# A change to a kernel

A Trainium2 kernel in Tile. Each change is traced through the code before it is run; then its result is given, and at the end why.

## The inputs

From the reference program:

~~~python
D_MODEL = 1024
BATCH = 1
SEQ = 1024
DEPTH = 2
D_MIX = D_MODEL
A_WIDTH = D_MIX // 2
A_GROUPS = 8
A_GDIM = A_WIDTH // A_GROUPS
CHUNK = 128
B_HEADS = 8
HEAD_DIM = (D_MIX - A_WIDTH) // B_HEADS
B_WIDTH = B_HEADS * HEAD_DIM
IDX_HEADS = 8
IDX_DIM = HEAD_DIM
TOPK_MAX = 256
Q_BLOCK = 128
ROPE_THETA = 10000.0
LN_EPS = 1e-5
ALPHA = (2.0 * DEPTH) ** 0.25
BETA = (8.0 * DEPTH) ** -0.25
SPLITS = (A_WIDTH, A_WIDTH, A_WIDTH, B_WIDTH, HEAD_DIM, HEAD_DIM, B_WIDTH,
          IDX_HEADS * IDX_DIM, IDX_DIM, IDX_HEADS)
D_IN = sum(SPLITS)
SPLIT_POINTS = tuple(int(p) for p in np.cumsum(SPLITS)[:-1])
kernel_name = "hymba_gmlp_dsa_deepnorm_adaln"
_drawn_inputs = setup_inputs
def setup_inputs(seed: int = 0) -> dict:
    key = jax.random.key(seed)
    ks = jax.random.split(key, 14)
    f32 = jnp.float32
    x = jax.random.normal(ks[0], (BATCH, SEQ, D_MODEL), f32)
    c = jax.random.normal(ks[1], (BATCH, D_MODEL), f32)
    offs = jax.random.randint(ks[2], (BATCH, 1), 0, 1024, dtype=jnp.int32)
    positions = (offs + jnp.arange(SEQ, dtype=jnp.int32)[None, :]).astype(jnp.int32)
    w_ada = 0.5 * D_MODEL ** -0.5 * jax.random.normal(ks[3], (DEPTH, D_MODEL, 3 * D_MODEL), f32)
    gate_one = jnp.concatenate([jnp.zeros((2 * D_MODEL,), f32), jnp.ones((D_MODEL,), f32)])
    b_ada = gate_one[None] + 0.02 * jax.random.normal(ks[4], (DEPTH, 3 * D_MODEL), f32)
    w_in = D_MODEL ** -0.5 * jax.random.normal(ks[5], (DEPTH, D_MODEL, D_IN), f32)
    v_norm_g = 1.0 + 0.02 * jax.random.normal(ks[6], (DEPTH, A_WIDTH), f32)
    v_norm_b = 0.02 * jax.random.normal(ks[7], (DEPTH, A_WIDTH), f32)
    w_spatial = CHUNK ** -0.5 * jax.random.normal(ks[8], (DEPTH, A_GROUPS, CHUNK, CHUNK), f32)
    b_spatial = 1.0 + 0.02 * jax.random.normal(ks[9], (DEPTH, A_GROUPS, CHUNK), f32)
    xavier = math.sqrt(2.0 / (D_MIX + D_MODEL))
    w_out = BETA * xavier * jax.random.normal(ks[10], (DEPTH, D_MIX, D_MODEL), f32)
    ln_g = 1.0 + 0.02 * jax.random.normal(ks[11], (DEPTH, D_MODEL), f32)
    ln_b = 0.02 * jax.random.normal(ks[12], (DEPTH, D_MODEL), f32)
    return {"x": x, "c": c, "positions": positions, "w_ada": w_ada, "b_ada": b_ada,
            "w_in": w_in, "v_norm_g": v_norm_g, "v_norm_b": v_norm_b,
            "w_spatial": w_spatial, "b_spatial": b_spatial, "w_out": w_out,
            "ln_g": ln_g, "ln_b": ln_b}
def setup_inputs(seed=0):
    import zlib
    import numpy as np
    out = dict(_drawn_inputs(seed))
    spreads = {}
    factors = {'v_norm_g': 26.204, 'v_norm_b': 27.34, 'b_spatial': 8.0}
    for name, (base, spread) in spreads.items():
        noise = np.random.default_rng([zlib.crc32(name.encode()), seed]).standard_normal(out[name].shape)
        drawn = base * np.exp(spread * noise) if base else spread * noise
        out[name] = __import__('jax').numpy.asarray(drawn.astype(out[name].dtype))
    for name, factor in factors.items():
        out[name] = (out[name] * factor).astype(out[name].dtype)
    return out
~~~

## The kernel

This version passes the check below. Parts that the changes do not touch are left out, as marked.

~~~python
import math
from contextlib import ExitStack
import concourse.bass as bass
import concourse.tile as tile
from concourse import mybir
from concourse.masks import make_identity
F32 = mybir.dt.float32
F32R = mybir.dt.float32r
BF16 = mybir.dt.bfloat16
F16 = mybir.dt.float16
I32 = mybir.dt.int32
I8 = mybir.dt.int8
AF = mybir.ActivationFunctionType
ALU = mybir.AluOpType
PSUM = bass.MemoryType.PSUM
P = 128
D = 1024
S = 1024
DEPTH = 2
NK = D // P
NB = S // P
HALF = 512
TOP = 256
EPS = 1e-5
ALPHA = (2.0 * DEPTH) ** 0.25
SCALE = 64 ** -0.5
NEG = -3.0e38
MAGIC = 12582912.0
TWO_PI = 2.0 * math.pi
C_U, C_V, C_ZA, C_Q, C_K, C_ZB, C_QI, C_KI = 0, 512, 1024, 1536, 2048, 2176, 2688, 3200
D_IN = 3272
def two_pi_parts():
    parts, rest = [], TWO_PI
    for _ in range(4):
        e = math.floor(math.log2(rest)) - 7
        p = math.floor(rest / 2.0 ** e) * 2.0 ** e
        parts.append(p)
        rest -= p
    parts.append(rest)
    return parts
class Trunk:
    BUFS = dict(h=16, ya=4, wr=2, w=6, r=6, kd=2, vv=1, q=2, ga=6, gb=3, gc=4)
    PBUFS = dict(acc=2, s=2, pt=3, o=1)
    ACT_BLOCKS = (6, 7)
    PACE = 1.0
    def __init__(self, ctx, tc, a):
        self.tc, self.nc, self.a = tc, tc.nc, a
        self.sb = ctx.enter_context(tc.tile_pool(name="sb", bufs=1))
        self.ps = ctx.enter_context(tc.tile_pool(name="ps", bufs=1, space=PSUM))
        self.cnt = 0
    def t(self, tag, shape, dt=F32, bufs=1):
        self.cnt += 1
        return self.sb.tile(list(shape), dt, tag=tag, bufs=bufs, name=f"{tag}_{self.cnt}")
    def u(self, tag, shape=(P, D), dt=F32):
        return self.t(tag, shape, dt, self.BUFS[tag])
    def g(self, tag, shape=(P, 512), dt=F32):
        return self.t(tag, shape, dt, self.BUFS[tag])
    def p(self, tag, shape=(P, 512), dt=F32):
        self.cnt += 1
        return self.ps.tile(list(shape), dt, tag=tag, bufs=self.PBUFS[tag], name=f"p{tag}_{self.cnt}")
    def col(self, tag, bufs=8, w=1, dt=F32):
        return self.t(tag, (P, w), dt, bufs)
    def copy(self, dst, src):
        self.nc.sync.dma_start(dst.bitcast(F32), src.bitcast(F32))
    def consts(self):
        nc, a = self.nc, self.a
        self.cond = self.col("cond", 1, NK)
        cT = self.col("cT", 1, NK)
        nc.sync.dma_start(cT, a["c"].rearrange("o (k p) -> p (o k)", p=P), allow_slow_non_contiguous=True)
        nc.scalar.activation(self.cond, cT, AF.Silu)
        self.invf = self.col("invf", 1)
        nc.sync.dma_start(self.invf, a["inv_freq"])
        self.ident = self.t("ident", [P, P])
        make_identity(nc, self.ident)
        self.mhalf = self.col("mhalf", 1)
        nc.gpsimd.memset(self.mhalf, -0.5)
        self.ones = self.col("ones", 1)
        nc.gpsimd.memset(self.ones, 1.0)
        self.mask3 = self.t("mask3", [P, 3 * P])
        nc.gpsimd.memset(self.mask3[:, 0:2 * P], 0.0)
        nc.gpsimd.memset(self.mask3[:, 2 * P:], NEG)
        nc.gpsimd.affine_select(out=self.mask3[:, P:2 * P], in_=self.mask3[:, P:2 * P],
                                compare_op=ALU.is_ge, fill=NEG, base=0,
                                pattern=[[-1, P]], channel_multiplier=1)
        dram = lambda name, shape, dt=F32: self.tc.dram_tile(list(shape), dt, name=name)
        self.cs_dram = dram("cs_tab", [2, P, S])
        self.q_dram = [[dram(f"q{l}{w}", [4, 8, 32, S], F32R) for w in range(2)] for l in range(DEPTH)]
        self.zs_dram = [dram(f"zs{l}", [4, P, S]) for l in range(DEPTH)]
        self.ya_dram = [dram(f"ya{l}", [4, P, S]) for l in range(DEPTH)]
        self.r_dram = [dram(f"r{l}", [S, D]) for l in range(DEPTH)]
        self.gate_dram = [dram(f"gate{l}", [1, D]) for l in range(DEPTH)]
        self.x1_dram = dram("x1", [S, D])
# ... lines 93 to 104 left out
        self.sin, self.cos = self.u("r"), self.u("r")
        nc.scalar.activation(self.sin, ang, AF.Sin)
        nc.scalar.activation(self.cos, ang, AF.Sin, scale=0.5)
        nc.vector.tensor_tensor(self.cos, self.cos, self.cos, op=ALU.mult)
# ... lines 109 to 111 left out
    def reload_tables(self):
        self.cos, self.sin = self.u("r"), self.u("r")
        self.nc.sync.dma_start(self.cos, self.cs_dram[0])
        self.nc.sync.dma_start(self.sin, self.cs_dram[1])
    def ada_begin(self, l):
        self.mod[l] = self.col("modT", 2, 2 * NK)
        bT = self.col("badaT", 2, 2 * NK)
        self.nc.sync.dma_start(bT, self.a["b_ada"][l, 0:2 * D].rearrange("(k p) -> p k", p=P), allow_slow_non_contiguous=True)
        self.nc.vector.tensor_scalar(bT[:, NK:], bT[:, NK:], 1.0, None, op0=ALU.add)
        self.bT = bT
    def ada_load(self, l, grp, k, tag="r"):
        w = self.u(tag)
        self.nc.sync.dma_start(w, self.a["w_ada"][l, k * P:(k + 1) * P, grp * D:(grp + 1) * D])
        return w
    def ada_sum(self, l, grp, eng, tag="r"):
        nc = self.nc
        acc = self.u("r")
# ... lines 129 to 156 left out
        yield
    def ada_pe(self, l, grp):
        nc = self.nc
        acc = [self.p("acc") for _ in range(2)]
# ... lines 161 to 168 left out
        for c in range(2):
            nc.scalar.activation(row[:, c * 512:(c + 1) * 512], acc[c][:1], AF.Copy)
            for j in range(c * 4, c * 4 + 4):
                nc.tensor.transpose(pt[:, j:j + 1], row[0:1, j * P:(j + 1) * P], self.ident[0:1, 0:1])
        js = slice(grp * NK, (grp + 1) * NK)
        nc.vector.tensor_tensor(self.mod[l][:, js], pt[:, :NK], self.bT[:, js], op=ALU.add)
        yield
    def ln_stats(self, src, n=D):
        nc = self.nc
        ch = n // 512
        st = self.t("bn", (P, 2, 6), bufs=4)
        for c in range(ch):
            nc.vector.bn_stats(st[:, c, :], src[:, c * 512:(c + 1) * 512])
        mv = self.col("mv", 4, 2)
        nc.vector.bn_aggr(mv, st[:, :ch, :])
        rs = self.col("rs", 4)
        nc.vector.tensor_scalar(rs, mv[:, 1:2], EPS, None, op0=ALU.add)
        nc.gpsimd.tensor_tensor(rs, rs, self.mhalf, op=ALU.pow)
        return mv, rs
    def norm(self, dst, src, mv, rs):
        self.nc.vector.tensor_scalar(dst, src, mv[:, 0:1], rs[:, 0:1], op0=ALU.subtract, op1=ALU.mult)
    def ln_row(self, x):
        mv, rs = self.ln_stats(x)
        self.norm(x, x, mv, rs)
        return x
    def hT_block(self, l, b, n, lo_eng, tags=("pt", "pt")):
        nc = self.nc
        half, c0 = b // 4, (b % 4) * P
        if b % 4 == 0:
            self.hh[half] = [self.u("h", (P, 2, HALF), F32R) for _ in range(4)]
            self.hl[half] = [self.u("h", (P, 2, HALF), F32R) for _ in range(4)]
        mod = self.mod[l]
        for kk in range(2):
            h = self.g("gc", (P, 4, P))
            pt = self.p(tags[kk])
            for k in range(4):
                kf = kk * 4 + k
                nc.tensor.transpose(pt[:, k * P:(k + 1) * P], n[:, kf * P:(kf + 1) * P], self.ident)
            for k in range(4):
                kf = kk * 4 + k
                nc.scalar.activation(h[:, k, :], pt[:, k * P:(k + 1) * P], AF.Identity,
                                     bias=mod[:, kf:kf + 1], scale=mod[:, NK + kf:NK + kf + 1])
                if kf % 2:
                    hv = h[:, k - 1:k + 1, :]
                    hh = self.hh[half][kf // 2][:, :, c0:c0 + P]
                    nc.vector.tensor_copy(hh, hv)
                    lo_eng.tensor_tensor(self.hl[half][kf // 2][:, :, c0:c0 + P], hv, hh.bitcast(F32), op=ALU.subtract)
    def load_row(self, src, b, tag="r"):
        x = self.u(tag)
        self.nc.sync.dma_start(x, src[b * P:(b + 1) * P, :])
        return x
    def split(self, hi, lo, src):
        self.nc.scalar.activation(hi, src, AF.Copy)
        self.nc.gpsimd.tensor_tensor(lo, src, hi.bitcast(F32), op=ALU.subtract)
    def load_pair(self, l, c0, rope, tag="w"):
        nc, w_in = self.nc, self.a["w_in"]
        raws = []
        for kk in range(2):
            raw = self.u("wr", (P, 4, 256))
            nc.sync.dma_start(raw, w_in[l, kk * 512:(kk + 1) * 512, c0:c0 + 256].rearrange("(k p) c -> p k c", p=P))
            raws.append(raw)
        hi, lo = [None] * 2, [None] * 2
        for j in range(2):
            hi[j] = self.u(tag, (P, NK, P), F32R)
            lo[j] = self.u(tag, (P, NK, P), F32R)
            for kk in range(2):
                raw = raws[kk]
                ks = slice(kk * 4, kk * 4 + 4)
                if rope:
                    rv = raw.rearrange("p k (h two d) -> p k h two d", h=4, two=2)[:, :, :, j, :]
                    self.split(hi[j][:, ks, :].rearrange("p k (h d) -> p k h d", h=4),
                               lo[j][:, ks, :].rearrange("p k (h d) -> p k h d", h=4), rv)
                else:
                    self.split(hi[j][:, ks, :], lo[j][:, ks, :], raw[:, :, j * P:(j + 1) * P])
        return hi, lo
    def load_kv(self, l):
        nc, w_in = self.nc, self.a["w_in"]
        r1 = self.u("wr", (P, NK, P))
        nc.sync.dma_start(r1, w_in[l, :, C_K:C_K + 128].rearrange("(k p) c -> p k c", p=P))
        r2 = self.u("wr", (P, NK, 72))
        nc.sync.dma_start(r2, w_in[l, :, C_KI:C_KI + 72].rearrange("(k p) c -> p k c", p=P))
        hi = [self.u("w", (P, NK, P), F32R) for _ in range(2)]
        lo = [self.u("w", (P, NK, P), F32R) for _ in range(2)]
        for j, d0, d1, src in ((0, 0, 32, r1[:, :, 0:32]), (0, 32, 64, r2[:, :, 0:32]), (0, 64, 128, r1[:, :, 64:128]),
                               (1, 0, 32, r1[:, :, 32:64]), (1, 32, 64, r2[:, :, 32:64]), (1, 64, 72, r2[:, :, 64:72])):
            self.split(hi[j][:, :, d0:d1], lo[j][:, :, d0:d1], src)
        return hi, lo
    def project(self, hi, lo, half, m=P, t0=0, tn=HALF):
        nc = self.nc
        acc = self.p("acc")
        for k in range(NK):
            hh, hl = self.hh[half][k // 2], self.hl[half][k // 2]
            for i, (w, h) in enumerate(((hi, hh), (hi, hl), (lo, hh))):
                nc.tensor.matmul(acc[:m, :tn], w[:, k, :m], h[:, k % 2, t0:t0 + tn],
                                 start=(k == 0 and i == 0), stop=(k == NK - 1 and i == 2))
        return acc
    def rope(self, pa, pb, m, t0, tn):
        nc = self.nc
        cos, sin = self.cos[:m, t0:t0 + tn], self.sin[:m, t0:t0 + tn]
        sa, sb_, o1, t1, o2, t2 = (self.g("ga")[:m, :tn] for _ in range(6))
        nc.scalar.activation(sa, pa[:m, :tn], AF.Copy)
        nc.scalar.activation(sb_, pb[:m, :tn], AF.Copy)
        nc.vector.tensor_tensor(o1, sa, cos, op=ALU.mult)
        nc.vector.tensor_tensor(t1, sb_, sin, op=ALU.mult)
        nc.vector.tensor_tensor(o1, o1, t1, op=ALU.subtract)
        nc.gpsimd.tensor_tensor(o2, sb_, cos, op=ALU.mult)
        nc.gpsimd.tensor_tensor(t2, sa, sin, op=ALU.mult)
        nc.gpsimd.tensor_tensor(o2, o2, t2, op=ALU.add)
        out = []
        for o, h in ((o1, t1), (o2, t2)):
            nc.scalar.activation(h.bitcast(F32R), o, AF.Copy)
            nc.gpsimd.tensor_tensor(o.bitcast(F32R), o, h, op=ALU.subtract)
            out.append((h, o))
        return out
    def kv(self, l, wts):
        nc = self.nc
        hi, lo = wts
        self.KD = [self.u("kd", dt=F32R) for _ in range(2)]
        self.KI = [self.u("r", dt=F32R) for _ in range(2)]
        self.V = self.u("vv", (P, NB, P), F32R)
        self.wi = self.t("wi", (P, NB, 8), bufs=2)
        for half in range(2):
            t0 = half * HALF
            pa = self.project(hi[0], lo[0], half)
            pb = self.project(hi[1], lo[1], half, m=72)
            vt = self.g("gc")
            nc.scalar.activation(vt[64:128], pa[64:128], AF.Copy)
            wt = self.g("gc")
            nc.scalar.activation(wt[64:72], pb[64:72], AF.Copy)
            o = self.rope(pa, pb, 64, t0, HALF)
            for hf in range(2):
                for w, src in enumerate(o[hf]):
                    for dup in range(2):
                        q0 = dup * 64 + hf * 32
                        self.copy(self.KI[w][q0:q0 + 32, t0:t0 + HALF], src[32:64])
                        self.copy(self.KD[w][q0:q0 + 32, t0:t0 + HALF], src[0:32])
            pt = self.p("pt")
            for b in range(4):
                nc.tensor.transpose(pt[:, b * 72:b * 72 + 64], vt[64:128, b * P:(b + 1) * P], self.ident[64:128, 64:128])
                nc.tensor.transpose(pt[:, b * 72 + 64:b * 72 + 72], wt[64:72, b * P:(b + 1) * P], self.ident[64:72, 64:72])
            pv = pt[:, :288].rearrange("p (b c) -> p b c", b=4)
            bs = slice(half * 4, half * 4 + 4)
            nc.scalar.activation(self.V[:, bs, 0:64], pv[:, :, 0:64], AF.Copy)
            nc.vector.tensor_tensor(self.V[:, bs, 64:128], pv[:, :, 0:64], self.V[:, bs, 0:64].bitcast(F32), op=ALU.subtract)
            nc.vector.tensor_scalar(self.wi[:, bs, :], pv[:, :, 64:72], float(8 ** -0.5), None, op0=ALU.mult)
            yield
    def queries(self, l, which, pair, wts):
        hi, lo = wts
        for half in range(2):
            h0, tn = (256, 256) if (which == 1 and half == 0) else (0, HALF)
            t0 = half * HALF + h0
            pa = self.project(hi[0], lo[0], half, t0=h0, tn=tn)
            pb = self.project(hi[1], lo[1], half, t0=h0, tn=tn)
            o = self.rope(pa, pb, P, t0, tn)
            for hf in range(2):
                for w, src in enumerate(o[hf]):
                    dst = self.q_dram[l][which][w * 2 + hf, pair * 4:pair * 4 + 4, :, t0:t0 + tn]
                    self.copy(dst.rearrange("h d t -> (h d) t"), src)
            yield
    def load_q(self, l, which, i):
        q = self.u("q", (P, 8, P), F32R)
        for s in range(4):
            self.copy(q[s * 32:(s + 1) * 32],
                      self.q_dram[l][which][s, :, :, i * P:(i + 1) * P].rearrange("h d t -> d h t"))
        return q
    def v_path(self, l, pr, wts):
        hi, lo = wts
        for j in range(2):
            self.ya.append(self.u("ya"))
            for half in range(2):
                acc = self.project(hi[j], lo[j], half)
                self.nc.scalar.activation(self.ya[pr * 2 + j][:, half * HALF:(half + 1) * HALF], acc, AF.Copy)
                yield
    def sgu_mm(self, vn):
        mx = self.p("o")
        for g in range(8):
            self.nc.tensor.matmul(mx[(g % 2) * 64:(g % 2) * 64 + 64, (g // 2) * P:(g // 2) * P + P],
                                  vn[:, g * 64:(g + 1) * 64], self.wsp[:, g, :], start=True, stop=True)
        return mx
    def sgu_setup(self, l):
        nc, a = self.nc, self.a
        raw = self.u("wr", (P, 8, P))
        nc.sync.dma_start(raw, a["w_spatial"][l].rearrange("g t s -> t g s"))
        nc.gpsimd.affine_select(out=raw, in_=raw, compare_op=ALU.is_ge, fill=0.0, base=0,
                                pattern=[[0, 8], [-1, P]], channel_multiplier=1)
        self.wsp = self.u("q", (P, 8, P))
        for hh in range(2):
            pt = self.p("pt")
            for g in range(4):
                nc.tensor.transpose(pt[:, g * P:(g + 1) * P], raw[:, hh * 4 + g, :], self.ident)
            nc.scalar.activation(self.wsp[:, hh * 4:hh * 4 + 4, :], pt.rearrange("p (g t) -> p g t", g=4), AF.Copy)
        self.vg = self.col("vg", 1, 4)
        nc.sync.dma_start(self.vg, a["v_norm_g"][l].rearrange("(j p) -> p j", p=P), allow_slow_non_contiguous=True)
        vb = self.g("gc")
        nc.sync.dma_start(vb, a["v_norm_b"][l].partition_broadcast(P))
        self.bsum = self.t("bsum", [P, 4, P])
        for g in range(2):
            nc.sync.dma_start(self.bsum[g * 64:(g + 1) * 64], a["b_spatial"][l].rearrange("(j g) t -> g j t", g=2)[g].partition_broadcast(64))
        mx = self.sgu_mm(vb)
        nc.vector.tensor_tensor(self.bsum, mx.rearrange("p (j t) -> p j t", j=4), self.bsum, op=ALU.add)
    def sgu(self, l):
        nc = self.nc
        for c in range(NB):
            cs = slice(c * P, (c + 1) * P)
            pt = self.p("pt")
            for j in range(4):
                nc.tensor.transpose(pt[:, j * P:(j + 1) * P], self.ya[j][:, cs], self.ident)
            mv, rs = self.ln_stats(pt, 512)
            vn = self.g("gc")
            self.norm(vn, pt, mv, rs)
            mx = self.sgu_mm(vn)
            for j in range(4):
                nc.vector.scalar_tensor_tensor(self.ya[j][:, cs], mx[:, j * P:(j + 1) * P], self.vg[:, j:j + 1],
                                               self.bsum[:, j, :], op0=ALU.mult, op1=ALU.add)
            yield
    def u_za(self, l, which, pr, wts):
        nc = self.nc
        hi, lo = wts
        for j in range(2):
            for half in range(2):
# ... lines 389 to 392 left out
                else:
                    g = self.g("gc")
                    nc.scalar.activation(g, acc, AF.Silu)
                    nc.gpsimd.tensor_tensor(y, y, g, op=ALU.mult)
                    nc.sync.dma_start(self.ya_dram[l][pr * 2 + j, :, half * HALF:(half + 1) * HALF], y)
                yield
    def zb(self, l, pr, wts):
        nc = self.nc
        hi, lo = wts
        for j in range(2):
            for half in range(2):
                acc = self.project(hi[j], lo[j], half)
                g = self.g("gc")
                nc.scalar.activation(g, acc, AF.Silu)
                nc.sync.dma_start(self.zs_dram[l][pr * 2 + j, :, half * HALF:(half + 1) * HALF], g)
                yield
    def chunks(self, i):
        n = max((i + 1) * P, 256)
        return [(0, n)] if n <= 512 else [(0, n // 2), (n // 2, n // 2)]
    SC_PS = ("s", "pt", "s", "pt", "pt")
    SC_R = ("gb", "gc")
    def scores(self, l, i):
        nc = self.nc
        n = (i + 1) * P
        q = self.load_q(l, 1, i)
        sc = self.t(f"sc{i}", [P, n])
        for c0, w in self.chunks(i):
            for h in range(8):
                self.scn += 1
                pl = self.p(self.SC_PS[self.scn % len(self.SC_PS)])
                for x in range(2):
                    nc.tensor.matmul(pl[:, :w], q[:, h, :], self.KI[x][:, c0:c0 + w], start=(x == 0), stop=(x == 1))
                r = self.g(self.SC_R[self.scn % len(self.SC_R)])
                nc.scalar.activation(r[:, :w], pl[:, :w], AF.Relu, scale=SCALE)
                wsc = self.wi[:, i, h:h + 1]
                if h == 0:
                    nc.vector.tensor_scalar(sc[:, c0:c0 + w], r[:, :w], wsc, 0.0, op0=ALU.mult, op1=ALU.add)
                else:
                    nc.vector.scalar_tensor_tensor(sc[:, c0:c0 + w], r[:, :w], wsc, sc[:, c0:c0 + w], op0=ALU.mult, op1=ALU.add)
        nc.vector.tensor_tensor(sc[:, i * P:n], sc[:, i * P:n], self.mask3[:, P:2 * P], op=ALU.add)
        return sc
    def count(self, sc, n, thr, op):
        j = self.t("junkd", [P, S], I8)
        cnt = self.col("cnt", 10)
        self.nc.vector.tensor_scalar(j[:, :n], sc, thr, None, op0=op, op1=ALU.add, accum_out=cnt)
        return cnt
    def int_tile(self):
        return self.col("bi", 18, 1, I32)
    def select(self, sc, i, on_act):
        nc = self.nc
        n = (i + 1) * P
        cnt = self.count(sc, n, 0.0, ALU.is_ge)
        m = self.int_tile()
        nc.vector.tensor_scalar(m, cnt, float(TOP), -1.0, op0=ALU.is_lt, op1=ALU.mult)
        f = self.int_tile()
        nc.vector.tensor_scalar(f, m, 1 << 30, -(1 << 31) if on_act else 0, op0=ALU.bitwise_xor, op1=ALU.bitwise_xor)
        yield
        for b in range(30, -1, -1):
            if on_act:
                j = self.t("junka", [P, S], I8)
                cnt = self.col("cnt", 10)
                nc.scalar.activation(j[:, :n], sc, AF.Sign, bias=f.bitcast(F32), accum_out=cnt)
                lim = float(2 * TOP - 1 - n)
            else:
                cnt = self.count(sc, n, f.bitcast(F32), ALU.is_ge)
                lim = float(TOP)
            dec = self.int_tile()
            nc.vector.tensor_scalar(dec, cnt, lim, float(1 << b), op0=ALU.is_lt, op1=ALU.mult)
            f2 = self.int_tile()
            nc.vector.scalar_tensor_tensor(f2, f, (1 << b) >> 1, dec, op0=ALU.bitwise_xor, op1=ALU.bitwise_xor)
            f = f2
            yield
        if on_act:
            mag, g, up = self.int_tile(), self.int_tile(), self.col("cnt", 10)
            nc.vector.tensor_scalar(mag, f, 0x7FFFFFFF, None, op0=ALU.bitwise_and)
            nc.vector.tensor_scalar(up, mag.bitcast(F32), 1.25 * 2.0 ** -24, 2.0 ** -149, op0=ALU.mult, op1=ALU.max)
            nc.vector.tensor_tensor(g.bitcast(F32), up, f.bitcast(F32), op=ALU.subtract)
            nc.vector.tensor_scalar(f, f, -(1 << 31), None, op0=ALU.bitwise_xor)
            cnt = self.count(sc, n, g.bitcast(F32), ALU.is_ge)
            ok = self.int_tile()
            nc.vector.tensor_scalar(ok, cnt, float(TOP), None, op0=ALU.is_ge)
            nc.vector.copy_predicated(f, ok, g)
            yield
        thr = f.bitcast(F32)
        cge = self.count(sc, n, thr, ALU.is_ge)
        eq = self.g("gb", [P, S], F16)
        ceq = self.col("cnt", 10)
        nc.vector.tensor_scalar(eq[:, :n], sc, thr, None, op0=ALU.is_equal, op1=ALU.add, accum_out=ceq)
        room = self.col("cnt", 10)
        nc.vector.tensor_tensor(room, ceq, cge, op=ALU.subtract)
        nc.vector.tensor_scalar(room, room, float(TOP), None, op0=ALU.add)
        pre = self.g("gb", [P, S], F16)
        nc.vector.tensor_tensor_scan(pre[:, :n], eq[:, :n], eq[:, :n], 0.0, op0=ALU.add, op1=ALU.max)
        nc.vector.scalar_tensor_tensor(eq[:, :n], pre[:, :n], room, eq[:, :n], op0=ALU.is_gt, op1=ALU.mult)
        nc.vector.scalar_tensor_tensor(sc, sc, thr, eq[:, :n], op0=ALU.is_lt, op1=ALU.max)
        nc.gpsimd.tensor_scalar(sc, sc, NEG, 0.0, op0=ALU.mult, op1=ALU.add)
        yield
    def att_begin(self, l, i, mask):
        q = self.load_q(l, 0, i)
        zs = self.g("gb", [P, 4, P])
        self.nc.sync.dma_start(zs, self.zs_dram[l][:, :, i * P:(i + 1) * P].rearrange("j p t -> p j t"))
        y = self.g("gb", [P, 4, P])
        return dict(i=i, mask=mask, q=q, zs=zs, y=y)
    def att_soft(self, A, g):
        nc = self.nc
        i, mask, q = A["i"], A["mask"], A["q"]
        ch = self.chunks(i)
        n = ch[-1][0] + ch[-1][1]
        pr = []
        for h in range(4):
            pm = self.u(self.ptags[self.pcnt % len(self.ptags)])
            self.pcnt += 1
            mx = self.col("mx", 8, 2)
            for ci, (c0, w) in enumerate(ch):
                ps = self.p("s")
                for x in range(2):
                    nc.tensor.matmul(ps[:, :w], q[:, g * 4 + h, :], self.KD[x][:, c0:c0 + w], start=(x == 0), stop=(x == 1))
                nc.vector.tensor_tensor_reduce(pm[:, c0:c0 + w], ps[:, :w], mask[:, c0:c0 + w], scale=1.0, scalar=NEG,
                                               op0=ALU.add, op1=ALU.max, accum_out=mx[:, ci:ci + 1])
            nb = self.col("nb")
            nc.vector.tensor_scalar(nb, mx[:, 0:1], mx[:, len(ch) - 1:len(ch)], -SCALE, op0=ALU.max, op1=ALU.mult)
            den = self.col("den")
            nc.scalar.activation(pm[:, :n], pm[:, :n], AF.Exp, bias=nb, scale=SCALE, accum_out=den)
            rd = self.col("rd")
            nc.vector.reciprocal(rd, den)
            nc.gpsimd.tensor_scalar(pm[:, :n], pm[:, :n], rd, 0.0, op0=ALU.mult, op1=ALU.add)
            pr.append(pm)
        A[g] = pr
    def att_pv(self, A, g):
        nc = self.nc
        i, y, pr = A["i"], A["y"], A[g]
        o = self.p("o")
        for kt in range(i + 1):
            pt = self.p("pt")
            for h in range(4):
                nc.tensor.transpose(pt[:, h * P:(h + 1) * P], pr[h][:, kt * P:(kt + 1) * P], self.ident)
            ph, pl = self.g("ga", dt=F32R), self.g("ga", dt=F32R)
            nc.scalar.activation(ph, pt, AF.Copy)
            nc.vector.tensor_tensor(pl, pt, ph.bitcast(F32), op=ALU.subtract)
            nc.tensor.matmul(o, self.V[:, kt, :], ph, start=(kt == 0), stop=False)
            nc.tensor.matmul(o, self.V[:, kt, :], pl, start=False, stop=(kt == i))
        tmp = self.g("ga")
        nc.scalar.activation(tmp[0:64], o[64:128], AF.Copy)
        ov = o.rearrange("p (j e t) -> p j e t", j=2, e=2)
        tv = tmp.rearrange("p (j e t) -> p j e t", j=2, e=2)
        for e in range(2):
            nc.vector.tensor_tensor(y[e * 64:e * 64 + 64, 2 * g:2 * g + 2, :], ov[0:64, :, e, :], tv[0:64, :, e, :], op=ALU.add)
        if g == 1:
            nc.vector.tensor_tensor(y, y, A["zs"], op=ALU.mult)
    def load_wout(self, l, part):
# ... lines 543 to 546 left out
        for k in range(4):
# ... lines 548 to 551 left out
            lo.append(self.u("h", dt=F32R))
            self.split(hi[k], lo[k], raw)
        return hi, lo
    def out_mm(self, w, y, nh):
        acc = self.p("acc")
        (wh, wl), (yh, yl) = w, y
        cs = slice(nh * 512, (nh + 1) * 512)
        for k in range(4):
            for i, (s, m) in enumerate(((yh, wh), (yh, wl), (yl, wh))):
                self.nc.tensor.matmul(acc, s[:, k, :], m[k][:, cs], start=(k == 0 and i == 0), stop=(k == 3 and i == 2))
        return acc
    def out_top(self, l, i, w):
        nc = self.nc
        rows = slice(i * P, (i + 1) * P)
        x = self.load_row(self.xin[l], i)
        y = self.g("gc", [P, 4, P], F32R), self.g("gc", [P, 4, P], F32R)
        self.copy(y[1], self.ya_dram[l][:, :, rows].rearrange("j p t -> p j t"))
        self.split(y[0], y[1], y[1].bitcast(F32))
        for nh in range(2):
            acc = self.out_mm(w, y, nh)
            xs = x[:, nh * 512:(nh + 1) * 512]
            nc.vector.scalar_tensor_tensor(xs, xs, ALPHA, acc, op0=ALU.mult, op1=ALU.add)
        nc.sync.dma_start(self.r_dram[l][rows, :], x)
    def out_bottom(self, l, i, w, y):
        nc = self.nc
        r = self.load_row(self.r_dram[l], i)
        ys = self.g("gc", [P, 4, P], F32R), self.g("gc", [P, 4, P], F32R)
        self.split(ys[0], ys[1], y)
        for nh in range(2):
            acc = self.out_mm(w, ys, nh)
            rv = r[:, nh * 512:(nh + 1) * 512]
            nc.vector.tensor_tensor(rv, rv, acc, op=ALU.add)
        self.ln_row(r)
        nc.gpsimd.tensor_tensor(r, r, self.lg, op=ALU.mult)
        nc.gpsimd.tensor_tensor(r, r, self.lb, op=ALU.add)
        nc.sync.dma_start(self.xout[l][i * P:(i + 1) * P, :], r)
        return r
    def run(self):
        nc, a = self.nc, self.a
        self.mod, self.hh, self.hl = [None] * DEPTH, [None, None], [None, None]
        self.ptags, self.pcnt, self.scn = ("ya", "w", "w", "ya", "w"), 0, 0
        self.consts()
        self.xin = [a["x"][0], self.x1_dram]
        self.xout = [self.x1_dram, a["out"][0]]
        self.ada_begin(0)
        self.rope_tables()
        xt = ["q", "q", "kd", "kd"]
        xs = []
        parts = [self.ada_pe(0, 0), self.ada_sum(0, 1, nc.vector, "wr")]
        for k in range(NK):
            for g in parts:
                next(g)
            if k % 2 == 1:
                xs.append(self.load_row(self.xin[0], len(xs), xt[len(xs)]))
                self.ln_row(xs[-1])
        for g in parts:
            next(g)
        wts = self.first_load(0)
        for b in range(NB):
            if b >= 4:
                xs.append(self.ln_row(self.load_row(self.xin[0], b)))
            self.hT_block(0, b, xs[b], nc.vector, ("pt", "s"))
        for l in range(DEPTH):
            wts = self.layer(l, wts)
    def first_load(self, l):
        return self.load_kv(l), self.load_pair(l, C_QI, True, "ya")
    def layer(self, l, wts):
        nc, a = self.nc, self.a
        last = l + 1 == DEPTH
# ... lines 621 to 633 left out
        specs += [(C_ZB + 256 * p, False, lambda w, p=p: self.zb(l, p, w)) for p in range(2)]
        back = []
        if l == 0:
            back.append(self.ada_sum(0, 2, nc.gpsimd))
        if not last:
            self.ada_begin(l + 1)
            back += [self.ada_sum(l + 1, grp, nc.gpsimd) for grp in range(3)]
        masks = {0: self.mask3[:, P:], 1: self.mask3}
        gens, owed = [], 0.0
        def side():
            nonlocal owed
            owed += self.PACE
            while owed >= 1:
                owed -= 1
                for g in gens:
                    next(g, None)
                while back and next(back[0], 1):
                    back.pop(0)
        w = self.load_pair(l, specs[0][0], specs[0][1])
        for n, (c0, rope, f) in enumerate(specs):
            nw = self.load_pair(l, specs[n + 1][0], specs[n + 1][1]) if n + 1 < len(specs) else None
            for _ in f(w):
                if n:
                    side()
            w = nw
            if n == 0:
                for i in range(2, NB):
                    masks[i] = self.scores(l, i)
                gens = [self.select(masks[i], i, i in self.ACT_BLOCKS) for i in range(NB - 1, 1, -1)]
                self.sgu_setup(l)
            if n == 2:
                for _ in self.sgu(l):
                    side()
        for g in gens + back:
            for _ in g:
                pass
        wt = self.load_wout(l, 0)
        wb = self.load_wout(l, 1)
        self.lg, self.lb = self.u("r"), self.u("r")
        nc.sync.dma_start(self.lg, a["ln_g"][l].partition_broadcast(P))
        nc.sync.dma_start(self.lb, a["ln_b"][l].partition_broadcast(P))
        tops, rows, nxt = list(range(NB)), {}, 0
        pend = None
        def post(A):
            i = A["i"]
            r = self.out_bottom(l, i, wb, A["y"])
            if not last and i >= 4:
                rows[i] = r
        for i in range(NB):
            A = self.att_begin(l, i, masks[i])
            for g in range(2):
                self.att_soft(A, g)
                if tops:
                    self.out_top(l, tops.pop(0), wt)
                if pend:
                    self.att_pv(*pend)
                    if pend[1] == 1:
                        post(pend[0])
                pend = (A, g)
                if not last and not tops and nxt < min(i, 4):
                    self.next_h(l + 1, nxt)
                    nxt += 1
        self.att_pv(*pend)
        post(pend[0])
        if not last:
            wts = self.first_load(l + 1)
            while nxt < NB:
                self.next_h(l + 1, nxt)
                nxt += 1
            return wts
    def next_h(self, l, b):
        x = self.ln_row(self.load_row(self.xin[l], b))
        self.hT_block(l, b, x, self.nc.gpsimd)
def body(tc, **a):
    with ExitStack() as ctx:
        Trunk(ctx, tc, a).run()
_INS = ["x", "c", "positions", "w_ada", "b_ada", "w_in", "v_norm_g", "v_norm_b",
        "w_spatial", "b_spatial", "w_out", "ln_g", "ln_b"]
def kernel(**inputs):
# ... lines 713 to 718 left out
    inputs = dict(inputs, inv_freq=np.tile(f, 4).reshape(P, 1))
    for name in _INS + ["inv_freq"]:
        arr = np.ascontiguousarray(inputs[name])
        arrays[f"in_{name}"] = arr
        args[name] = nc.dram_tensor(f"in_{name}", arr.shape, mybir.dt.from_np(arr.dtype), kind="ExternalInput").ap()
    args["out"] = nc.dram_tensor("out_0", (1, S, D), F32, kind="ExternalOutput").ap()
    with tile.TileContext(nc, schedule_with_timeline_sim=True) as tc:
        body(tc, **args)
    r = run_bass_kernel_spmd(nc, [arrays], core_ids=[0])
    return r.results[0]["out_0"]
~~~

## The check

Each version is built for the chip and then run in the instruction-level simulator with its race detector on. The run must end, and the outputs must be finite and agree with the reference within bounds. A version can fail by a data race, a semaphore race, a deadlock, NaN or inf, wrong values, a read of memory that it has not written, or a refusal by the build. The simulator fills memory that was never written with NaN and refuses most reads of bytes that still belong to an earlier tile. Tile gives a tile its slot at its first write; tiles of one tag take their slots in the order in which the code first writes them, while other ready work may be reordered; a deadlock over slots is found when the kernel is built. The race detector takes semaphore waits and drains, with what follows from them, as order. Queue order serves between TensorE's matmuls and transposes, except in the row-tile case below; on another engine it does not order a compute instruction's write after an earlier compute instruction's read, whatever the distance. It also counts as data races, when nothing orders them, two engines on one PSUM bank and 32-partition quadrant, reads included; two matmuls from different row tiles of one tiling mode into one bank and quadrant; and two Pool instructions in which different Q7 cores both read or both write the same 16 partitions, the cores being counted from each operand's start partition. A wait on an engine's compute instruction covers its earlier compute instructions. Most reads of SBUF or PSUM bytes last written under another tensor's name are refused, padding included.

## Change 1, to the kernel above

~~~diff
--- before.py
+++ after.py
@@ -41,8 +41,12 @@
 class Trunk:
     BUFS = dict(h=16, ya=4, wr=2, w=6, r=6, kd=2, vv=1, q=2, ga=6, gb=3, gc=4)
     PBUFS = dict(acc=2, s=2, pt=3, o=1)
-    ACT_BLOCKS = (6, 7)
+    GROUPS = ((7, 4), (6,), (5, 3, 2))
+    ACT_GROUPS = (0, 1)
+    MASK_AT = (-1, -1, 2, 3, 5, 7)
     PACE = 1.0
+    RDVE = 1
+    BACK = 2
     def __init__(self, ctx, tc, a):
         self.tc, self.nc, self.a = tc, tc.nc, a
         self.sb = ctx.enter_context(tc.tile_pool(name="sb", bufs=1))
@@ -187,9 +191,15 @@
         return mv, rs
     def norm(self, dst, src, mv, rs):
         self.nc.vector.tensor_scalar(dst, src, mv[:, 0:1], rs[:, 0:1], op0=ALU.subtract, op1=ALU.mult)
-    def ln_row(self, x):
+    NORM = 1
+    def ln_row(self, x, bit=0):
         mv, rs = self.ln_stats(x)
-        self.norm(x, x, mv, rs)
+        if self.NORM & bit:
+            nb = self.col("nmb", 2)
+            self.nc.vector.tensor_scalar(nb, mv[:, 0:1], rs[:, 0:1], -1.0, op0=ALU.mult, op1=ALU.mult)
+            self.nc.scalar.activation(x, x, AF.Identity, bias=nb, scale=rs[:, 0:1])
+        else:
+            self.norm(x, x, mv, rs)
         return x
     def hT_block(self, l, b, n, lo_eng, tags=("pt", "pt")):
         nc = self.nc
@@ -262,8 +272,9 @@
                 nc.tensor.matmul(acc[:m, :tn], w[:, k, :m], h[:, k % 2, t0:t0 + tn],
                                  start=(k == 0 and i == 0), stop=(k == NK - 1 and i == 2))
         return acc
-    def rope(self, pa, pb, m, t0, tn):
-        nc = self.nc
+    def rope(self, pa, pb, m, t0, tn, e2=None):
+        nc = self.nc
+        e2 = e2 or nc.gpsimd
         cos, sin = self.cos[:m, t0:t0 + tn], self.sin[:m, t0:t0 + tn]
         sa, sb_, o1, t1, o2, t2 = (self.g("ga")[:m, :tn] for _ in range(6))
         nc.scalar.activation(sa, pa[:m, :tn], AF.Copy)
@@ -271,9 +282,9 @@
         nc.vector.tensor_tensor(o1, sa, cos, op=ALU.mult)
         nc.vector.tensor_tensor(t1, sb_, sin, op=ALU.mult)
         nc.vector.tensor_tensor(o1, o1, t1, op=ALU.subtract)
-        nc.gpsimd.tensor_tensor(o2, sb_, cos, op=ALU.mult)
-        nc.gpsimd.tensor_tensor(t2, sa, sin, op=ALU.mult)
-        nc.gpsimd.tensor_tensor(o2, o2, t2, op=ALU.add)
+        e2.tensor_tensor(o2, sb_, cos, op=ALU.mult)
+        e2.tensor_tensor(t2, sa, sin, op=ALU.mult)
+        e2.tensor_tensor(o2, o2, t2, op=ALU.add)
         out = []
         for o, h in ((o1, t1), (o2, t2)):
             nc.scalar.activation(h.bitcast(F32R), o, AF.Copy)
@@ -295,7 +306,7 @@
             nc.scalar.activation(vt[64:128], pa[64:128], AF.Copy)
             wt = self.g("gc")
             nc.scalar.activation(wt[64:72], pb[64:72], AF.Copy)
-            o = self.rope(pa, pb, 64, t0, HALF)
+            o = self.rope(pa, pb, 64, t0, HALF, self.nc.vector if self.RDVE else self.nc.gpsimd)
             for hf in range(2):
                 for w, src in enumerate(o[hf]):
                     for dup in range(2):
@@ -319,7 +330,7 @@
             t0 = half * HALF + h0
             pa = self.project(hi[0], lo[0], half, t0=h0, tn=tn)
             pb = self.project(hi[1], lo[1], half, t0=h0, tn=tn)
-            o = self.rope(pa, pb, P, t0, tn)
+            o = self.rope(pa, pb, P, t0, tn, self.nc.vector if which and self.RDVE else self.nc.gpsimd)
             for hf in range(2):
                 for w, src in enumerate(o[hf]):
                     dst = self.q_dram[l][which][w * 2 + hf, pair * 4:pair * 4 + 4, :, t0:t0 + tn]
@@ -416,8 +427,8 @@
         n = (i + 1) * P
         q = self.load_q(l, 1, i)
         sc = self.t(f"sc{i}", [P, n])
-        for c0, w in self.chunks(i):
-            for h in range(8):
+        for h in range(8):
+            for c0, w in self.chunks(i):
                 self.scn += 1
                 pl = self.p(self.SC_PS[self.scn % len(self.SC_PS)])
                 for x in range(2):
@@ -431,54 +442,64 @@
                     nc.vector.scalar_tensor_tensor(sc[:, c0:c0 + w], r[:, :w], wsc, sc[:, c0:c0 + w], op0=ALU.mult, op1=ALU.add)
         nc.vector.tensor_tensor(sc[:, i * P:n], sc[:, i * P:n], self.mask3[:, P:2 * P], op=ALU.add)
         return sc
-    def count(self, sc, n, thr, op):
+    def count(self, sc, n, thr, op, out):
         j = self.t("junkd", [P, S], I8)
-        cnt = self.col("cnt", 10)
-        self.nc.vector.tensor_scalar(j[:, :n], sc, thr, None, op0=op, op1=ALU.add, accum_out=cnt)
-        return cnt
+        self.nc.vector.tensor_scalar(j[:, :n], sc, thr, None, op0=op, op1=ALU.add, accum_out=out)
     def int_tile(self):
-        return self.col("bi", 18, 1, I32)
-    def select(self, sc, i, on_act):
-        nc = self.nc
-        n = (i + 1) * P
-        cnt = self.count(sc, n, 0.0, ALU.is_ge)
+        return self.col("bi", 14, 4, I32)
+    def cnt_tile(self):
+        return self.col("cnt", 12, 4)
+    def select(self, scs, blocks, on_act):
+        nc, G = self.nc, len(blocks)
+        ns = [(i + 1) * P for i in blocks]
+        cnt = self.cnt_tile()
+        for c in range(G):
+            self.count(scs[c], ns[c], 0.0, ALU.is_ge, cnt[:, c:c + 1])
         m = self.int_tile()
-        nc.vector.tensor_scalar(m, cnt, float(TOP), -1.0, op0=ALU.is_lt, op1=ALU.mult)
+        nc.vector.tensor_scalar(m[:, :G], cnt[:, :G], float(TOP), -1.0, op0=ALU.is_lt, op1=ALU.mult)
         f = self.int_tile()
-        nc.vector.tensor_scalar(f, m, 1 << 30, -(1 << 31) if on_act else 0, op0=ALU.bitwise_xor, op1=ALU.bitwise_xor)
+        nc.vector.tensor_scalar(f[:, :G], m[:, :G], 1 << 30, -(1 << 31) if on_act else 0, op0=ALU.bitwise_xor, op1=ALU.bitwise_xor)
         yield
         for b in range(30, -1, -1):
-            if on_act:
-                j = self.t("junka", [P, S], I8)
-                cnt = self.col("cnt", 10)
-                nc.scalar.activation(j[:, :n], sc, AF.Sign, bias=f.bitcast(F32), accum_out=cnt)
-                lim = float(2 * TOP - 1 - n)
-            else:
-                cnt = self.count(sc, n, f.bitcast(F32), ALU.is_ge)
-                lim = float(TOP)
-            dec = self.int_tile()
-            nc.vector.tensor_scalar(dec, cnt, lim, float(1 << b), op0=ALU.is_lt, op1=ALU.mult)
+            cnt, dec = self.cnt_tile(), self.int_tile()
+            for c in range(G):
+                thr = f[:, c:c + 1].bitcast(F32)
+                if on_act:
+                    j = self.t("junka", [P, S], I8)
+                    nc.scalar.activation(j[:, :ns[c]], scs[c], AF.Sign, bias=thr, accum_out=cnt[:, c:c + 1])
+                    nc.vector.tensor_scalar(dec[:, c:c + 1], cnt[:, c:c + 1], float(2 * TOP - 1 - ns[c]), float(1 << b),
+                                            op0=ALU.is_lt, op1=ALU.mult)
+                else:
+                    self.count(scs[c], ns[c], thr, ALU.is_ge, cnt[:, c:c + 1])
+            if not on_act:
+                nc.vector.tensor_scalar(dec[:, :G], cnt[:, :G], float(TOP), float(1 << b), op0=ALU.is_lt, op1=ALU.mult)
             f2 = self.int_tile()
-            nc.vector.scalar_tensor_tensor(f2, f, (1 << b) >> 1, dec, op0=ALU.bitwise_xor, op1=ALU.bitwise_xor)
+            nc.vector.scalar_tensor_tensor(f2[:, :G], f[:, :G], (1 << b) >> 1, dec[:, :G], op0=ALU.bitwise_xor, op1=ALU.bitwise_xor)
             f = f2
             yield
         if on_act:
-            mag, g, up = self.int_tile(), self.int_tile(), self.col("cnt", 10)
-            nc.vector.tensor_scalar(mag, f, 0x7FFFFFFF, None, op0=ALU.bitwise_and)
-            nc.vector.tensor_scalar(up, mag.bitcast(F32), 1.25 * 2.0 ** -24, 2.0 ** -149, op0=ALU.mult, op1=ALU.max)
-            nc.vector.tensor_tensor(g.bitcast(F32), up, f.bitcast(F32), op=ALU.subtract)
-            nc.vector.tensor_scalar(f, f, -(1 << 31), None, op0=ALU.bitwise_xor)
-            cnt = self.count(sc, n, g.bitcast(F32), ALU.is_ge)
-            ok = self.int_tile()
-            nc.vector.tensor_scalar(ok, cnt, float(TOP), None, op0=ALU.is_ge)
-            nc.vector.copy_predicated(f, ok, g)
-            yield
-        thr = f.bitcast(F32)
-        cge = self.count(sc, n, thr, ALU.is_ge)
+            mag, g, up = self.int_tile(), self.int_tile(), self.cnt_tile()
+            nc.vector.tensor_scalar(mag[:, :G], f[:, :G], 0x7FFFFFFF, None, op0=ALU.bitwise_and)
+            nc.vector.tensor_scalar(up[:, :G], mag[:, :G].bitcast(F32), 1.25 * 2.0 ** -24, 2.0 ** -149, op0=ALU.mult, op1=ALU.max)
+            nc.vector.tensor_tensor(g[:, :G].bitcast(F32), up[:, :G], f[:, :G].bitcast(F32), op=ALU.subtract)
+            nc.vector.tensor_scalar(f[:, :G], f[:, :G], -(1 << 31), None, op0=ALU.bitwise_xor)
+            cnt, ok = self.cnt_tile(), self.int_tile()
+            for c in range(G):
+                self.count(scs[c], ns[c], g[:, c:c + 1].bitcast(F32), ALU.is_ge, cnt[:, c:c + 1])
+            nc.vector.tensor_scalar(ok[:, :G], cnt[:, :G], float(TOP), None, op0=ALU.is_ge)
+            nc.vector.copy_predicated(f[:, :G], ok[:, :G], g[:, :G])
+        for c, i in enumerate(blocks):
+            self.thr[i] = f[:, c:c + 1].bitcast(F32)
+        yield
+    def select_mask(self, sc, i):
+        nc = self.nc
+        n = (i + 1) * P
+        thr = self.thr[i]
+        cnt = self.cnt_tile()
+        cge, ceq, room = (cnt[:, k:k + 1] for k in range(3))
+        self.count(sc, n, thr, ALU.is_ge, cge)
         eq = self.g("gb", [P, S], F16)
-        ceq = self.col("cnt", 10)
         nc.vector.tensor_scalar(eq[:, :n], sc, thr, None, op0=ALU.is_equal, op1=ALU.add, accum_out=ceq)
-        room = self.col("cnt", 10)
         nc.vector.tensor_tensor(room, ceq, cge, op=ALU.subtract)
         nc.vector.tensor_scalar(room, room, float(TOP), None, op0=ALU.add)
         pre = self.g("gb", [P, S], F16)
@@ -486,7 +507,6 @@
         nc.vector.scalar_tensor_tensor(eq[:, :n], pre[:, :n], room, eq[:, :n], op0=ALU.is_gt, op1=ALU.mult)
         nc.vector.scalar_tensor_tensor(sc, sc, thr, eq[:, :n], op0=ALU.is_lt, op1=ALU.max)
         nc.gpsimd.tensor_scalar(sc, sc, NEG, 0.0, op0=ALU.mult, op1=ALU.add)
-        yield
     def att_begin(self, l, i, mask):
         q = self.load_q(l, 0, i)
         zs = self.g("gb", [P, 4, P])
@@ -513,7 +533,7 @@
             nc.vector.tensor_scalar(nb, mx[:, 0:1], mx[:, len(ch) - 1:len(ch)], -SCALE, op0=ALU.max, op1=ALU.mult)
             den = self.col("den")
             nc.scalar.activation(pm[:, :n], pm[:, :n], AF.Exp, bias=nb, scale=SCALE, accum_out=den)
-            rd = self.col("rd")
+            rd = self.col("rd", 6)
             nc.vector.reciprocal(rd, den)
             nc.gpsimd.tensor_scalar(pm[:, :n], pm[:, :n], rd, 0.0, op0=ALU.mult, op1=ALU.add)
             pr.append(pm)
@@ -572,24 +592,26 @@
             xs = x[:, nh * 512:(nh + 1) * 512]
             nc.vector.scalar_tensor_tensor(xs, xs, ALPHA, acc, op0=ALU.mult, op1=ALU.add)
         nc.sync.dma_start(self.r_dram[l][rows, :], x)
-    def out_bottom(self, l, i, w, y):
-        nc = self.nc
-        r = self.load_row(self.r_dram[l], i)
-        ys = self.g("gc", [P, 4, P], F32R), self.g("gc", [P, 4, P], F32R)
-        self.split(ys[0], ys[1], y)
+    def bottom_split(self, l, A):
+        A["r"] = self.load_row(self.r_dram[l], A["i"])
+        A["ys"] = self.g("gc", [P, 4, P], F32R), self.g("gc", [P, 4, P], F32R)
+        self.split(A["ys"][0], A["ys"][1], A["y"])
+    def out_bottom(self, l, A, w):
+        nc = self.nc
+        i, r = A["i"], A["r"]
         for nh in range(2):
-            acc = self.out_mm(w, ys, nh)
+            acc = self.out_mm(w, A["ys"], nh)
             rv = r[:, nh * 512:(nh + 1) * 512]
             nc.vector.tensor_tensor(rv, rv, acc, op=ALU.add)
-        self.ln_row(r)
+        self.ln_row(r, 2)
         nc.gpsimd.tensor_tensor(r, r, self.lg, op=ALU.mult)
         nc.gpsimd.tensor_tensor(r, r, self.lb, op=ALU.add)
         nc.sync.dma_start(self.xout[l][i * P:(i + 1) * P, :], r)
-        return r
     def run(self):
         nc, a = self.nc, self.a
         self.mod, self.hh, self.hl = [None] * DEPTH, [None, None], [None, None]
         self.ptags, self.pcnt, self.scn = ("ya", "w", "w", "ya", "w"), 0, 0
+        self.rows, self.thr = {}, {}
         self.consts()
         self.xin = [a["x"][0], self.x1_dram]
         self.xout = [self.x1_dram, a["out"][0]]
@@ -647,8 +669,9 @@
                 owed -= 1
                 for g in gens:
                     next(g, None)
-                while back and next(back[0], 1):
-                    back.pop(0)
+                if n >= self.BACK:
+                    while back and next(back[0], 1):
+                        back.pop(0)
         w = self.load_pair(l, specs[0][0], specs[0][1])
         for n, (c0, rope, f) in enumerate(specs):
             nw = self.load_pair(l, specs[n + 1][0], specs[n + 1][1]) if n + 1 < len(specs) else None
@@ -659,7 +682,7 @@
             if n == 0:
                 for i in range(2, NB):
                     masks[i] = self.scores(l, i)
-                gens = [self.select(masks[i], i, i in self.ACT_BLOCKS) for i in range(NB - 1, 1, -1)]
+                gens = [self.select([masks[i] for i in grp], grp, k in self.ACT_GROUPS) for k, grp in enumerate(self.GROUPS)]
                 self.sgu_setup(l)
             if n == 2:
                 for _ in self.sgu(l):
@@ -672,38 +695,52 @@
         self.lg, self.lb = self.u("r"), self.u("r")
         nc.sync.dma_start(self.lg, a["ln_g"][l].partition_broadcast(P))
         nc.sync.dma_start(self.lb, a["ln_b"][l].partition_broadcast(P))
-        tops, rows, nxt = list(range(NB)), {}, 0
-        pend = None
-        def post(A):
-            i = A["i"]
-            r = self.out_bottom(l, i, wb, A["y"])
-            if not last and i >= 4:
-                rows[i] = r
-        for i in range(NB):
-            A = self.att_begin(l, i, masks[i])
-            for g in range(2):
-                self.att_soft(A, g)
-                if tops:
-                    self.out_top(l, tops.pop(0), wt)
-                if pend:
-                    self.att_pv(*pend)
-                    if pend[1] == 1:
-                        post(pend[0])
-                pend = (A, g)
-                if not last and not tops and nxt < min(i, 4):
-                    self.next_h(l + 1, nxt)
-                    nxt += 1
-        self.att_pv(*pend)
-        post(pend[0])
+        steps = [(i, g) for i in range(NB) for g in range(2)]
+        A = {}
+        T = len(steps)
+        fns = self.stages(l, A, masks, wt, wb, last, steps)
+        for t in range(-1, T + 2):
+            for k, tm in enumerate(self.MASK_AT):
+                if tm == t:
+                    self.select_mask(masks[k + 2], k + 2)
+            for f, lag in fns:
+                if 0 <= t - lag < T:
+                    f(*steps[t - lag])
+            if not last:
+                if t in self.NX:
+                    self.next_x(l + 1, self.NX.index(t))
+                if t in self.NH:
+                    self.next_hT(l + 1, self.NH.index(t))
         if not last:
             wts = self.first_load(l + 1)
-            while nxt < NB:
-                self.next_h(l + 1, nxt)
-                nxt += 1
+            for b in range(4, NB):
+                self.next_x(l + 1, b)
+                self.next_hT(l + 1, b)
             return wts
-    def next_h(self, l, b):
-        x = self.ln_row(self.load_row(self.xin[l], b))
-        self.hT_block(l, b, x, self.nc.gpsimd)
+    LAG_P = 2
+    NX = (8, 10, 12, 14)
+    NH = (9, 11, 13, 15)
+    def stages(self, l, A, masks, wt, wb, last, steps):
+        def soft(i, g):
+            if g == 0:
+                A[i] = self.att_begin(l, i, masks[i])
+            self.att_soft(A[i], g)
+        def top(i, g):
+            b = 2 * i + g
+            if b < NB:
+                self.out_top(l, b, wt)
+        def pv(i, g):
+            self.att_pv(A[i], g)
+            if g == 1:
+                self.bottom_split(l, A[i])
+        def post(i, g):
+            if g == 1:
+                self.out_bottom(l, A[i], wb)
+        return [(soft, 0), (top, 0), (post, self.LAG_P), (pv, 1)]
+    def next_x(self, l, b):
+        self.rows[b] = self.ln_row(self.load_row(self.xin[l], b), 1)
+    def next_hT(self, l, b):
+        self.hT_block(l, b, self.rows.pop(b), self.nc.gpsimd)
 def body(tc, **a):
     with ExitStack() as ctx:
         Trunk(ctx, tc, a).run()
~~~

### Trace

1. The diff, in order.
 - Constants: `GROUPS`, `ACT_GROUPS`, `MASK_AT`, `BACK=2`, `RDVE=1`.
 - `ln_row` gains a ScalarE form using tag `nmb` (2 slots).
 - `rope` gains `e2`, which is VectorE for kv and for the index queries.
 - `scores` swaps the h and chunk loops.
 - `count` writes a given column. `bi` goes from 18 slots of width 1 to 14 of width 4, and `cnt` from 10 to 12 of width 4.
 - `select` works on groups, and its tail moves to `select_mask` (tag `gb`).
 - `rd` goes from 8 to 6 slots.
 - `out_bottom` is split in two. `side` delays `back`.
 - The attention loop becomes steps t = -1..17 with lags. `next_h` becomes `next_x` and `next_hT`.

2. Space. A width-4 column is 16 B against 4 B, and both pad to 32 B. `bi` + `cnt` goes from 28 to 26 slots, `rd` loses 2 and `nmb` adds 2. The total falls by 64 B per partition, so no new space is needed.

3. `ln_row`. `nb` = mean·rs·(-1). ScalarE then computes rs·x + nb, which equals (x − mean)·rs. Bias and scale are legal [P,1] pointers. The calls use bits 0, 1 and 2. With `NORM = 1`, only `next_x` takes the ScalarE path, and `out_bottom` with bit 2 gives 0 and keeps `norm`. The values hold.

4. `rope`. The `e2` operations are two-input fp32 SBUF operations starting at partition 0, legal on VectorE. There are six `ga` tiles and six slots, as before. The later Pool subtraction reads `o2` through the tile dependency.

5. `scores`. For i=7, n=1024, chunks are (0,512) and (512,512). At h=0 both chunks are written by the `tensor_scalar` branch, and h=1 reads them afterwards. For i=2 there is one chunk of 384. No column of `sc` is read before it is written, and the diagonal add comes after all.

6. `select` columns: are any unwritten ones read? Group (5,3,2) has G=3. Counts fill `cnt` columns 0..2, and `m`, `f`, `dec` and `f2` use `[:, :3]`. Group (7,4) is on ScalarE: each c writes `cnt[:, c]` and then `dec[:, c]`, and `f2[:, :2]` reads both. In the tail, `mag`, `up`, `g` and `ok` are all written over `:G` before use. Column 3 is never read. This closes by `[:, :G]` on every whole-group operation.

7. Block 4 moves to the Sign search. Here n=640, so lim = 512−1−640 = −129. The sign sum is 2G'+E−n, where G' counts entries above and E entries equal. With E=1 the test means G'+1 ≥ 256, which is right. With E=2 and G'=254 the test at the value fails, and the search stops one float below. Then `g` = one float up, its count is 256, and `copy_predicated` takes it.
 Exact zeros from Relu are likelier near the median that block 4 selects. The first VectorE count settles the sign, so threshold 0 is never itself tested. All trials fail, f ends as -0.0, and g = 2^-149 counts fewer than 256, so f flipped gives +0.0. That is the right threshold. The limit uses `ns[c]`, so 7 and 4 do not share one.

8. `self.thr[i]` holds a view of `f` until `select_mask`: do the 14 `bi` slots suffice? Each generator has 1+31+1 = 33 yields, so they end in the same round. After group 0's last `f2`, groups 1 and 2 take 4 tiles; the final round takes `mag`, `g` and `ok` for two groups, 6 more. That is 10 later tiles, below 14 even under strict rotation. The number of `side` calls depends partly on left-out lines of `layer`. If slots come from a free pool, three held `f` tiles are harmless in any case. `select_mask` allocates no `bi` tile, and layer 1's come after layer 0's masks.

9. `cnt`: `select_mask` takes one tile with columns 0..2 for cge, ceq and room. `cge` and `ceq` are written before the `room` subtraction, and 12 slots are ample.

10. Mask order. `MASK_AT` gives blocks 2,3 at t=-1, 4 at 2, 5 at 3, 6 at 5, 7 at 7. The soft stage of block i starts at t=2i, so first reads come at 4, 6, 8, 10, 12, 14. Every mask is finalised earlier in the code, in the tile that `masks[i]` names.

11. `gb`, 3 slots: does the new interleaving lock? `zs_i` is written at t=2i, and `y_i` is first written in `att_pv` at 2i+1; both end at 2i+2 in pv(i,1) and `bottom_split`.
 - t=2: `select_mask(4)` stands before pv(0,1). `zs_0` and `y_0` hold two slots, `eq` takes the third, and `pre` must wait for a release that stands later in the code. Does that release need a later `gb` tile?
 - pv(0,1) reads probabilities from soft(0,1), and uses `pt`, `o`, `ga` and `V`. Its final product reads `zs_0` and `y_0`. None of these comes from `pre` or `zs_1`.
 - Neighbouring tags do not tie it either: soft(1,0) uses `mask3` and `q_1`, and top(2) uses `r`, `gc` and `acc`, none of them behind `gb`. So pv(0,1) is ready work and may be placed ahead, frees `zs_0`, and `pre` proceeds. There is no cycle.
 - t=3: `zs_1`, `eq` and `pre` make 3; `y_1` follows their release. t=5 and t=7 look the same with `zs_2` and `zs_3`. At t=-1 nothing of attention is live.

12. The probability tiles. Soft(t) runs before pv(t−1), so 8 live. In the pattern ya,w,w,ya,w, any 8 in a row hold at most 4 `ya` and 5 `w`, within 4 and 6.

13. `gc`, 4 slots. `ys_i` lives from 2i+2 to post at 2i+3. Before that post, top takes 2 more while t<8: 2+2=4. At t=9, post(3,1) precedes `next_hT(0)`. It fits.

14. `r`, 6 slots. `lg` and `lb` stay. At t=8 `r_3` and row 0 join, making 4. Before that an `x` of `out_top` makes 4. `rows.pop` ends each row in the next step.

15. `h`. The printed loads suggest 16 tiles for the two `load_wout` calls (partly left out). The top weights end at t=7, while `next_hT(0)` writes 8 new tiles at t=9. The second half starts at b=4 after the loop, past post(7,1) at t=17.

16. DRAM order. post(i,1) writes x1 block i at t=2i+3 = 3,5,7,9, while `next_x` reads blocks 0..3 at 8,10,12,14; blocks 4..7 are read after t=17. `r_dram` block i is written by top at t=i and read at 2i+2. The range ends at 17, so pv(7,1) at 16 and post(7,1) at 17 both run.

17. `BACK=2` only delays the ada sums. The final `for g in gens + back` drains them before `load_wout` and any use of `mod[1]`. The bodies of `ada_sum` are partly left out, but less runs early than before.

18. `rd` with 6 slots: each goes from the reciprocal to one Pool multiply, with no long hold. Each new write into a shared column tile is a plain tile access, ordered by Tile.

19. Weighing. No certain fault was found. The riskiest new access is `pre` of block 4 at t=2, which needs a fourth `gb` buffer until pv(0,1) ends. It closes because the product with `A["zs"]` depends on nothing behind it, so a build deadlock is the remaining risk. Next come the held `thr` views, closed by the equal yield counts. The forecast is a pass.

Verdict before the run: it passes the check (chance of passing: 80 in 100).

### Result

The version passed the check.

## Why change 1 passed

A near version deadlocked:

~~~text
DeadlockException: Deadlock detected!
Tile wr_2295_7607 (needed by I-7608, InstDMACopy from kernel.py::230) is waiting for a slot of tag 'wr' of pool 'sb' (bufs=2); all of that tag's slots are held by wr_2289_7587, wr_2290_7589.
Tile h_1743_5785 (needed by I-5801, InstTensorCopy from kernel.py::216) is waiting for a slot of tag 'h' of pool 'sb' (bufs=16); all of that tag's slots are held by h_1431_4804, h_1432_4805, h_1434_4811, h_1435_4812, h_1437_4818, h_1438_4819, h_1440_4825, h_1441_4826, h_1444_4834, h_1445_4835, h_1447_4841, h_1448_4842, h_1450_4848, h_1451_4849, h_1453_4855, h_1454_4856.
[cut]
~~~

From that version to this one (the hunks that bear on the fault; 8 others are left out):

~~~diff
--- before.py
+++ after.py
@@ -683,8 +700,16 @@
         T = len(steps)
         fns = self.stages(l, A, masks, wt, wb, last, steps)
-        for t in range(T + 2):
+        for t in range(-1, T + 2):
+            for k, tm in enumerate(self.MASK_AT):
+                if tm == t:
+                    self.select_mask(masks[k + 2], k + 2)
             for f, lag in fns:
                 if 0 <= t - lag < T:
                     f(*steps[t - lag])
+            if not last:
+                if t in self.NX:
+                    self.next_x(l + 1, self.NX.index(t))
+                if t in self.NH:
+                    self.next_hT(l + 1, self.NH.index(t))
         if not last:
             wts = self.first_load(l + 1)
@@ -693,6 +718,7 @@
                 self.next_hT(l + 1, b)
             return wts
-    LAG_X = 4
-    LAG_H = 5
+    LAG_P = 2
+    NX = (8, 10, 12, 14)
+    NH = (9, 11, 13, 15)
     def stages(self, l, A, masks, wt, wb, last, steps):
         def soft(i, g):
@@ -711,13 +737,7 @@
             if g == 1:
                 self.out_bottom(l, A[i], wb)
-        def nx(i, g):
-            if g == 1 and i < 4 and not last:
-                self.next_x(l + 1, i)
-        def nh(i, g):
-            if g == 1 and i < 4 and not last:
-                self.next_hT(l + 1, i)
-        return [(soft, 0), (top, 0), (post, 2), (pv, 1), (nx, self.LAG_X), (nh, self.LAG_H)]
+        return [(soft, 0), (top, 0), (post, self.LAG_P), (pv, 1)]
     def next_x(self, l, b):
-        self.rows[b] = self.ln_row(self.load_row(self.xin[l], b))
+        self.rows[b] = self.ln_row(self.load_row(self.xin[l], b), 1)
     def next_hT(self, l, b):
         self.hT_block(l, b, self.rows.pop(b), self.nc.gpsimd)
~~~

The place most easily broken is the `h` pool. It has 16 slots, and the two `load_wout` calls fill it: the message's 16 holders fit two sets of four hi/lo pairs. The first set, `wt`, is read by `out_top` for b = 0..7, the last at t=7. The rule, from the check's account of Tile and the message: a new `h` tile waits until a holder's last reader has run.

The near version ran `nh` with `LAG_H = 5`. Block 0 sits at step 1, so `next_hT` came at t=6, one step before `out_top` 7. Its `tensor_copy` is the reported `InstTensorCopy` waiting for `h_1743_5785`.

Why `out_top` 7 could not run ahead is not named. Likely `gc`: `ys` of block 2 and the two `h` staging tiles of `hT_block` fill its four slots. `out_top` 7 needs `gc`; the product that frees `ys` takes its `acc` tiles after those of `out_top` 7. The `wr` wait is likely downstream, in the next layer's weight loads.

`NH = (9, 11, 13, 15)` puts the first `hT_block` after t=7, when the eight `wt` tiles are free. Blocks 4 to 7 follow the loop, after the last use of `wb` at t=17.

On a chip. No chip run of this version is shown, and a pass in the simulator leaves that open.

The trace in hindsight. Step 15 decided it: top weights end at t=7, eight new `h` tiles start at t=9, and the second eight follow t=17. Step 13 closes the linked `gc` count. Step 19, however, ranked `pre` in `gb` as the riskiest access, while the near failure sat in `h`. The pass settles the build-deadlock doubts of steps 11 and 19 and the held `thr` slots of step 8. Step 15 leaned on the partly left-out `load_wout`, step 17 on the partly left-out `ada_sum`, and step 8 on unseen lines of `layer` and a guess about the slot pool.

To carry over. When a software-pipelined Tile loop moves the producer of the next layer's tiles, compare the step of its first write with the last reader of the tiles filling that tag. Then check whether that reader needs other tags the waiting producer holds.
